# A change to a kernel

A Trainium2 kernel in raw Bass. Each change is traced through the code before it is run; then its result is given, and at the end why.

## The inputs

From the reference program:

~~~python
D_MODEL = 1024
BATCH = 1
SEQ = 1024
DEPTH = 2
HEAD_DIM = 64
N_MIXERS = 4
HEADS_PER_MIXER = D_MODEL // (N_MIXERS * HEAD_DIM)
GROUP_WIDTH = HEADS_PER_MIXER * HEAD_DIM
MIX_WIDTH = N_MIXERS * GROUP_WIDTH
BLOCK = 128
NORM_EPS = 1e-6
MLA_Q_RANK = 192
MLA_KV_RANK = 128
MLA_NOPE = 32
MLA_ROPE = 32
MLA_V = HEAD_DIM
ROPE_BASE = 10000.0
DILATED_PAIRS = ((128, 1), (512, 4), (2048, 16))
DIL_ALIGN = BLOCK * 16
SWA_WINDOW = 128
SWA_KV_HEADS = 2
SWA_GROUP = HEADS_PER_MIXER // SWA_KV_HEADS
N_GROUPS = 4
EXPERTS_PER_GROUP = 8
N_EXPERTS = N_GROUPS * EXPERTS_PER_GROUP
TOP_K = 2
D_EXPERT = 256
EXPERT_BLOCK = 128
IN_SPLITS = (MLA_Q_RANK, MLA_KV_RANK, MLA_ROPE, 3 * GROUP_WIDTH, 3 * GROUP_WIDTH, HEADS_PER_MIXER, GROUP_WIDTH, 2 * SWA_KV_HEADS * HEAD_DIM)
IN_WIDTH = sum(IN_SPLITS)
kernel_name = 'hybrid_headgroup_mla_dilated_fox_swa_hmoe'
_drawn_inputs = setup_inputs
def setup_inputs(seed: int = 0) -> dict:
    key = jax.random.key(seed)
    ks = jax.random.split(key, 20)
    def nrm(k, shape, scale):
        return jax.random.normal(k, shape, jnp.float32) * scale
    def gain(k, shape):
        return 1.0 + 0.02 * jax.random.normal(k, shape, jnp.float32)
    H = HEADS_PER_MIXER
    return {
        'x': nrm(ks[0], (BATCH, SEQ, D_MODEL), 1.0),
        'norm1_g': gain(ks[1], (DEPTH, D_MODEL)),
        'w_in': nrm(ks[2], (DEPTH, D_MODEL, IN_WIDTH), D_MODEL ** -0.5),
        'mla_gcq': gain(ks[3], (DEPTH, MLA_Q_RANK)),
        'mla_gckv': gain(ks[4], (DEPTH, MLA_KV_RANK)),
        'mla_wuq': nrm(ks[5], (DEPTH, MLA_Q_RANK, H * (MLA_NOPE + MLA_ROPE)), MLA_Q_RANK ** -0.5),
        'mla_wukv': nrm(ks[6], (DEPTH, MLA_KV_RANK, H * (MLA_NOPE + MLA_V)), MLA_KV_RANK ** -0.5),
        'qk_gq': gain(ks[7], (DEPTH, N_MIXERS, HEAD_DIM)),
        'qk_gk': gain(ks[8], (DEPTH, N_MIXERS, HEAD_DIM)),
        'fox_bf': 2.0 + 0.5 * jax.random.normal(ks[9], (DEPTH, H), jnp.float32),
        'sink': nrm(ks[10], (DEPTH, H), 0.5),
        'w_o': nrm(ks[11], (DEPTH, MIX_WIDTH, D_MODEL), 0.5 * MIX_WIDTH ** -0.5),
        'norm2_g': gain(ks[12], (DEPTH, D_MODEL)),
        'w_rg': nrm(ks[13], (DEPTH, D_MODEL, N_GROUPS), D_MODEL ** -0.5),
        'b_rg': nrm(ks[14], (DEPTH, N_GROUPS), 0.01),
        'w_re': nrm(ks[15], (DEPTH, D_MODEL, N_EXPERTS), D_MODEL ** -0.5),
        'b_re': nrm(ks[16], (DEPTH, N_EXPERTS), 0.01),
        'w1': nrm(ks[17], (DEPTH, N_EXPERTS, D_MODEL, D_EXPERT), D_MODEL ** -0.5),
        'w3': nrm(ks[18], (DEPTH, N_EXPERTS, D_MODEL, D_EXPERT), D_MODEL ** -0.5),
        'w2': nrm(ks[19], (DEPTH, N_EXPERTS, D_EXPERT, D_MODEL), D_EXPERT ** -0.5),
    }
def setup_inputs(seed=0):
    import zlib
    import numpy as np
    out = dict(_drawn_inputs(seed))
    spreads = {}
    factors = {'norm1_g': 2.763,
     'mla_gcq': 6.918,
     'mla_gckv': 5.742,
     'qk_gq': 3.596,
     'qk_gk': 4.575,
     'sink': 8.0}
    for name, (base, spread) in spreads.items():
        noise = np.random.default_rng([zlib.crc32(name.encode()), seed]).standard_normal(out[name].shape)
        drawn = base * np.exp(spread * noise) if base else spread * noise
        out[name] = jnp.asarray(drawn.astype(out[name].dtype))
    for name, factor in factors.items():
        out[name] = (out[name] * factor).astype(out[name].dtype)
    return out
~~~

## The kernel

This version passes the check below. Parts that the changes do not touch are left out, as marked.

~~~python
from contextlib import ExitStack
import concourse.bass as bass
from concourse import mybir
ALU = mybir.AluOpType
ACT = mybir.ActivationFunctionType
AX = mybir.AxisListType
F32 = mybir.dt.float32
I32 = mybir.dt.int32
U32 = mybir.dt.uint32
P = 128
EPS = 1e-6
NEG = -1e30
HD = 64
HEADS = 4
MIXERS = 4
NQR, NKV, NROPE, NNOPE = 192, 128, 32, 32
GW = HEADS * HD
START_LOADS, START_LATE = 16 * 2, 16 * 2
CHUNKS = (352, 384, 384, 384, 388, 512)
AUG = HD + 2
BIG = 1e30
class Signal:
    def __init__(self, sem, per_pass):
        self.sem, self.per_pass = sem, per_pass
    def at(self, done, k):
        return done * self.per_pass + k
def trunk(nc, ins, consts, scratch, out):
    x_in = ins["x"]
    _, SEQ, D = x_in.shape
    L = ins["w_in"].shape[0]
    NT = SEQ // P
    KT = D // P
    E = ins["w1"].shape[1]
    F = ins["w1"].shape[3]
    NG = ins["w_rg"].shape[2]
    PER = E // NG
    R = NG + E
# ... lines 38 to 46 left out
    with ctx:
# ... lines 48 to 52 left out
        r_win = sb("r_win", [P, KT * W1D])
        r_tile = sb("r_tile", [P, 8 * SEQ])
        bank_pairs = [ctx.enter_context(nc.psum_tensor(f"banks{b}", [P, 1024], F32)) for b in range(4)]
        banks = [bank_pairs[b // 2][:, 512 * (b % 2):512 * (b % 2) + 512] for b in range(8)]
        fixed = sb("fixed", [P, 4 * P + E + 2 * NT * (NROPE // 2)])
        ident, ones, upto, before = (fixed[:, n * P:(n + 1) * P] for n in range(4))
        iota = fixed[:, 4 * P:4 * P + E]
# ... lines 60 to 71 left out
        route_b = sb("route_b", [P, R])
# ... lines 73 to 81 left out
        gates = sb("gates", [P, NT, 2])
        base_row = sb("base_row", [P, NT, 2])
        rel = sb("rel", [P, NT, 2])
# ... lines 85 to 91 left out
        s.ins = ins
        s.KT = KT
        s.NT = NT
        s.NG = NG
        s.R = R
# ... lines 97 to 99 left out
        s.r_win = r_win
# ... lines 101 to 107 left out
        s.route_b = route_b
        s.next_layer = {e.engine: e.alloc_register("next_layer") for e in (nc.sync, nc.scalar)}
        project_sems = project_signals(s)
        with nc.Block() as block:
            @block.sync
            def _(sp):
                sp.dma_start(fixed[:, :], consts["fixed"]).then_inc(start_loads.sem, 16)
                for j in range(2):
                    sp.dma_start(r_tile[:, j * D:(j + 1) * D], x_f[j * P:(j + 1) * P]).then_inc(
                        project_sems.x[j].sem, 16)
                sp.wait_ge(start_sets.sem, 1)
                sp.dma_start(table.rearrange("(p c) o -> p (c o)", p=P), zeros_i).then_inc(start_loads.sem, 16)
                sp.wait_ge(project_sems.small.sem, project_sems.small.per_pass)
                load_w_in(sp, s, project_sems, 0)
                sp.dma_start(out_f, x_f).then_inc(start_late.sem, 16)
                sp.dma_start(tokid[:, :], consts["tokid"]).then_inc(start_late.sem, 16)
            @block.scalar
            def _(act):
                act.wait_ge(start_sets.sem, 2)
                load_tables(act, s, project_sems, 0)
            @block.vector
            def _(dve):
                nc.vector.memset(zeros_i, 0).then_inc(start_sets.sem, 1)
                nc.vector.memset(eps[:, :], EPS)
                nc.vector.memset(never[:, :], NEG)
                nc.vector.memset(gain_raw[:, :], 1.0)
                nc.vector.memset(gain_qk[:, :], 1.0)
                nc.vector.memset(gain_lat[:, :], 1.0)
                nc.vector.memset(junk[:, :], 0.0).then_inc(start_sets.sem, 1)
        s.project_sems = project_sems
        s.D = D
        s.E = E
        s.F = F
        s.PER = PER
# ... lines 142 to 144 left out
        s.base_row = base_row
        s.before = before
# ... lines 147 to 153 left out
        s.gates = gates
        s.ident = ident
        s.iota = iota
# ... lines 157 to 164 left out
        s.rel = rel
# ... lines 166 to 191 left out
        with nc.Fori(0, L) as layer:
            project(nc, s, project_sems, layer)
# ... lines 194 to 199 left out
        with nc.Block() as block:
            @block.sync
            def _(sp):
                for w_in in project_sems.w_in:
                    sp.wait_ge(w_in.sem, 16 * (L + 1))
                sp.wait_ge(project_sems.small.sem, project_sems.small.at(L, project_sems.small.per_pass))
class Shared:
    pass
def bcast(ap, shape):
    return ap.to_broadcast(shape)
def w_in_chunk(s, c):
    return s.r_win[:, s.KT * s.coff[c]:s.KT * (s.coff[c] + CHUNKS[c])].rearrange("p (k n) -> p k n", k=s.KT)
def layer_tables(s, layer):
    ins = s.ins
    gq, gk = ins["qk_gq"][layer], ins["qk_gk"][layer]
    cq, ck = ins["mla_gcq"][layer], ins["mla_gckv"][layer]
    tabs = [(s.gain1[:, :], ins["norm1_g"][layer].rearrange("(p k) -> p k", k=s.KT)),
# ... lines 217 to 219 left out
    for n, gain in enumerate((gq, gk)):
        tabs.append((s.gain_a[:, HEADS * n:HEADS * (n + 1), :],
                     bcast(gain[0].partition_broadcast(P).unsqueeze(1), [P, HEADS, HD])))
        tabs.append((s.gain_raw[0:HD, MIXERS * n + 1:MIXERS * (n + 1)].unsqueeze(2),
                     gain[1:MIXERS].rearrange("m (p o) -> p m o", o=1)))
    for dst, name in ((s.sink_b, "sink"), (s.fox_b, "fox_bf")):
        tabs.append((dst[:, :], ins[name][layer].partition_broadcast(P)))
    return tabs
def late_tables(s, layer):
    return [(s.gain2[:, :], s.ins["norm2_g"][layer].rearrange("(p k) -> p k", k=s.KT)),
            (s.route_b[:, 0:s.NG], s.ins["b_rg"][layer].partition_broadcast(P)),
            (s.route_b[:, s.NG:s.R], s.ins["b_re"][layer].partition_broadcast(P))]
# ... lines 232 to 239 stand in the diff
    sig = s.counted
    NT = s.NT
    g = Shared()
    g.w_in = [sig(f"w_in_loaded{c}", 16) for c in range(len(CHUNKS))]
    g.small = sig("layer_tables_loaded", 16 * len(layer_tables(s, 0)))
    g.late = sig("late_tables_loaded", 16 * 3)
# ... lines 246 to 251 left out
    g.mm = sig("projected", 6 * NT)
# ... lines 253 to 257 left out
    g.lo = sig("latentT_ready", 3 * NT)
# ... lines 259 to 263 left out
    g.wl = sig("expand_weights_loaded", 0)
    g.gq = sig("gain_tables_ready", 1)
    return g
def project(nc, s, g, layer):
    P_, NT, KT = P, s.NT, s.KT
    D = s.D
# ... lines 270 to 281 left out
    w_l = s.w_lat
    bk = s.banks
    ins = s.ins
    def blockfn(block):
        @block.sync
        def _(sp):
            sp.wait_ge(s.start_late.sem, START_LATE)
            with sp.Fori(0, NT // 2 - 1) as i:
                for j in range(2):
                    sp.wait_ge(g.uT.sem, g.uT.at(layer, 2 * (2 * i + j + 1)))
                    sp.dma_start(x_t[j], s.out_f[bass.ds((2 * i + 2 + j) * P, P)]).then_inc(g.x[j].sem, 16)
        @block.tensor
        def _(pe):
            def transpose_x(i, j):
                pe.wait_ge(g.x[j].sem, g.x[j].at(layer, 16 * (i + 1)))
                xs = x_t[j].rearrange("p (q k) -> p k q", k=KT)
                for k in range(KT):
                    mm = pe.transpose(bk[3 + k // 4][:, (k % 4) * P:(k % 4 + 1) * P], xs[:, k, :], s.ident[:, :])
                mm.then_inc(g.xT.sem, 1)
            def tile(i, j, last):
                t = 2 * i + j
                def chunk(c):
# ... lines 304 to 312 left out
                    for k in range(KT):
                        mm = pe.matmul(bk[b][:, 0:CHUNKS[c]], uT[j][:, k, :], w_ch[c][:, k, :],
                                       start=(k == 0), stop=(k == KT - 1))
                    mm.then_inc(g.mm.sem, 1)
# ... lines 317 to 323 left out
                for n, (a, b) in enumerate(((0, 128), (128, 192), (192, 320))):
                    mm = pe.transpose(bk[5][0:b - a, n * P:(n + 1) * P], lat[j][:, a:b], s.ident[:, :])
                mm.then_inc(g.lT.sem, 1)
                chunk(4)
                chunk(5)
                pe.wait_ge(g.lo.sem, g.lo.at(layer, 3 * t + 3))
                pe.wait_ge(g.wl.sem, layer * 48 + 48)
                pe.wait_ge(g.ao.sem, g.ao.at(layer, 4 * t + 1))
                pe.matmul(bk[6][:, 0:GW], latT[j][:, 0, :], w_l[:, 0:GW], start=True, stop=False)
                pe.matmul(bk[6][:, 0:GW], latT[j][0:64, 1, :], w_l[0:64, GW:2 * GW], start=False, stop=True)
                pe.matmul(bk[7][:, 0:384], latT[j][:, 2, :], w_l[:, 2 * GW:2 * GW + 384],
# ... lines 335 to 339 left out
                tile(i, 1, False)
            tile(NT // 2 - 1, 0, False)
            tile(NT // 2 - 1, 1, True)
        @block.scalar
        def _(act):
            act.dma_start(w_l[:, 0:GW], ins["mla_wuq"][layer][0:128]).then_inc(g.wl.sem, 16)
            act.dma_start(w_l[0:64, GW:2 * GW], ins["mla_wuq"][layer][128:192]).then_inc(g.wl.sem, 16)
            act.dma_start(w_l[:, 2 * GW:2 * GW + 384], ins["mla_wukv"][layer]).then_inc(g.wl.sem, 16)
            for dst, src in late_tables(s, layer):
                act.dma_start(dst, src).then_inc(g.late.sem, 16)
            act.wait_ge(g.small.sem, g.small.at(layer, g.small.per_pass))
            def square_x(i, j):
                t = 2 * i + j
                act.wait_ge(g.x[j].sem, g.x[j].at(layer, 16 * (i + 1)))
                nc.scalar.activation(uT_flat[j], x_t[j], ACT.Square, scale=D ** -0.5,
# ... lines 355 to 358 left out
            def tile(i, j, last):
                t = 2 * i + j
                def evac(c):
                    n = 6 * j + c
                    b = n % 3
                    act.wait_ge(g.mm.sem, g.mm.at(layer, 6 * t + c + 1))
                    if c == 0:
                        act.wait_ge(g.x_r.sem, g.x_r.at(layer, t + 1))
                        dst = lat[j]
                    elif c < 3:
                        dst = pm[1][:, t, (c - 1) * 384:c * 384]
                    elif c < 5:
                        dst = pm[2][:, t, (c - 3) * 384:(c - 2) * 384]
                    else:
                        dst = pm[3][:, t, :]
# ... lines 374 to 393 left out
                for n in range(3):
                    q = 64 if n == 1 else P
                    nc.scalar.activation(latT[j][0:q, n, :], bk[5][0:q, n * P:(n + 1) * P], ACT.Copy,
                                         scale=s.gain_lat[0:q, n:n + 1]).then_inc(g.lo.sem, 1)
# ... lines 398 to 408 left out
        def _(dve):
# ... lines 410 to 459 left out
        def _(pool):
# ... lines 461 to 491 left out
PAIRS = MIXERS * HEADS // 2
# ... lines 493 to 519 left out
    steps = [Step(i, nt) for i in range(2 * nt * PAIRS)]
# ... lines 521 to 532 left out
    ring = [("qk", (0, q)) for q in range(8)]
# ... lines 534 to 541 left out
def attend_signals(s):
    sig = s.counted
    NT = s.NT
    steps, _ = plan_steps(NT)
# ... lines 546 to 554 left out
    g.causal = sig("causal_table_loaded", 16)
# ... lines 556 to 560 left out
    g.lg = sig("logits_done", n)
# ... lines 562 to 570 left out
    g.on = sig("heads_normalised", HEADS * MIXERS)
# ... lines 572 to 574 left out
def attend(nc, s, g, layer):
    NT, SEQ = s.NT, s.SEQ
    bk, pm = s.banks, s.pm
    w = s.r_win
    steps, issued = plan_steps(NT)
    ring = plan_ring(steps)
# ... lines 581 to 591 left out
    negmax, den, sinkexp, rden = (
        w[:, 18496 + 32 * n:18528 + 32 * n].rearrange("p (a b) -> p a b", a=HEADS) for n in range(4))
    causal = s.w_lat[:, 0:SEQ]
# ... lines 595 to 610 left out
    with nc.Block() as block:
        @block.sync
        def _(sp):
            sp.dma_start(causal, s.consts["causal"]).then_inc(g.causal.sem, 16)
            for m in (1, 3):
                if m == 3:
                    sp.wait_ge(g.on.sem, g.on.at(layer, 2 * HEADS))
                    sp.dma_start(s.w_o, s.ins["w_o"][layer].rearrange("(k p) n -> p k n", p=P)).then_inc(g.wo.sem, 16)
                for h in range(HEADS):
                    if h >= 2 or m == 3:
                        pair = 2 * m + h // 2
                        sp.wait_ge(g.mx.sem, g.mx.at(layer, 2 * NT * pair))
                    src, n = (s.consts["dilated"][h], SEQ) if m == 1 else (s.consts["window"][h], 2 * P)
                    sp.dma_start(bias[h % 2][:, 0:n], src).then_inc(g.bias[h % 2].sem, 16)
        @block.tensor
        def _(pe):
# ... lines 627 to 633 left out
            def transpose_heads(pair, q):
                j, a, half = q // 4, q // 2 % 2, q % 2
                K = AUG if pair // 2 == 2 else HD
                wait_alone(pe, s, g.stage.sem, g.stage.at(layer, stages_done(pair, j)))
                bank = bank_for(("qk", (pair, q)))
                for t in range(4):
                    mm = pe.transpose(bank[0:K, t * P:(t + 1) * P], (qs, ks)[a][j][:, 4 * half + t, 0:K],
                                      s.ident[:, :])
                mm.then_inc(g.qkt.sem, 1)
            def transpose_mix(pair, half):
                pe.wait_ge(g.on.sem, g.on.at(layer, 2 * pair + 2))
                bank = bank_for(("mix", (pair, half)))
                for t in range(4):
                    mm = pe.transpose(bank[:, t * P:(t + 1) * P], o_s[:, 4 * half + t, :], s.ident[:, :])
                mm.then_inc(g.ot.sem, 1)
            def logits(st):
                K = AUG if st.m == 2 else HD
                pe.wait_ge(g.qko.sem, g.qko.at(layer, 8 * st.pair + 4 * st.j + 4))
                used = {st.bank + c // 512 for c, _ in st.blocks}
                before = [x.i for x in steps[:st.i] if used & {x.bank + c // 512 for c, _ in x.blocks}]
                if before:
                    pe.wait_ge(g.mx.sem, g.mx.at(layer, before[-1] + 1))
                q = 2 * (st.pair % 2) + st.j
                for c, cw in st.blocks:
                    mm = pe.matmul(bk[st.bank + c // 512][:, 0:cw], qT[q][0:K, st.qb * P:(st.qb + 1) * P],
                                   kT[q][0:K, st.k0 + c:st.k0 + c + cw], start=True, stop=True)
                mm.then_inc(g.lg.sem, 1)
            def transpose_weights(st):
                pe.wait_ge(g.ex.sem, g.ex.at(layer, st.i + 1))
                for c, cw in st.blocks:
                    bank = bank_for(("w2" if c else "w", st.i))
                    for b in range(0, cw, P):
                        at = st.at + c + b
                        mm = pe.transpose(bank[:, b:b + P], weights[:, at:at + P], s.ident[:, :])
                    mm.then_inc(g.pt.sem, 1)
            def values(st):
# ... lines 670 to 672 left out
                v0 = 384 + HD * (st.head // 2) if st.window else 2 * GW + HD * st.head
                for b in range(0, st.nk, P):
                    if b == 512:
                        pe.wait_ge(g.pd.sem, g.pd.at(layer, seconds(st)))
                    mm = pe.matmul(bk[6 + st.j][:, st.qb * HD:(st.qb + 1) * HD], pT[st.i % 2][:, b:b + P],
                                   pm[st.m][:, (st.k0 + b) // P, v0:v0 + HD], start=(b == 0),
                                   stop=(b == st.nk - P))
                mm.then_inc(g.pv.sem, 1)
            for q in range(8):
                transpose_heads(0, q)
            pe.wait_ge(g.fxd.sem, g.fxd.at(layer, 3))
            ls = s.fox[:, 3]
            pe.matmul(bk[6][:, 0:NT * HEADS], s.upto[:, :], ls.rearrange("p t h -> p (t h)"),
                      start=True, stop=False)
            for t in range(NT - 1):
                left = NT - 1 - t
                mm = pe.matmul(bk[6][:, (t + 1) * HEADS:NT * HEADS], s.ones[:, :],
                               bcast(ls[:, t:t + 1, :], [P, left, HEADS]),
                               start=False, stop=(t == NT - 2))
            mm.then_inc(g.fxp.sem, 1)
            pe.wait_ge(g.fxo.sem, g.fxo.at(layer, 2))
            for st in steps:
                for i in issued[st.i]:
                    logits(steps[i])
                if mix_half(st) is not None:
                    transpose_mix(st.pair - 1, mix_half(st))
                if qk_group(st) is not None:
                    transpose_heads(st.pair + 1, qk_group(st))
                transpose_weights(st)
                if st.i > 0:
                    values(steps[st.i - 1])
            values(steps[-1])
            for half in range(2):
                transpose_mix(PAIRS - 1, half)
        @block.scalar
        def _(act):
# ... lines 709 to 716 left out
            def exponentials(st):
                act.wait_ge(g.ng.sem, g.ng.at(layer, st.i + 1))
                x = weights[:, st.at:st.at + st.nk]
                nc.scalar.activation(x, x, ACT.Exp, bias=negmax[:, st.slot, st.qb:st.qb + 1],
                                     accum_out=den[:, st.slot, st.qb:st.qb + 1]).then_inc(g.ex.sem, 1)
# ... lines 722 to 735 left out
        def _(dve):
# ... lines 737 to 739 left out
            nc.vector.tensor_tensor(s.fox[:, 0], s.fg[:, :, :], bcast(s.fox_b[:, :].unsqueeze(1), [P, NT, HEADS]),
                                    ALU.add).then_inc(g.fxd.sem, 1)
            def scale_head(pair, j):
                m, h = pair // 2, 2 * (pair % 2) + j
                kv = pair % 2 if m == 3 else h
                for dst, col, r in ((qs[j], HD * h, 8 * m + h), (ks[j], GW + HD * kv, 8 * m + HEADS + kv)):
                    nc.vector.tensor_tensor(dst[:, :, 0:HD], pm[m][:, :, col:col + HD],
                                            bcast(s.rs[:, :, r:r + 1], [P, NT, HD]),
                                            ALU.mult).then_inc(g.stage.sem, 1)
# ... lines 749 to 752 left out
            def evac_heads(pair, q):
                j, a, half = q // 4, q // 2 % 2, q % 2
                m = pair // 2
                K = AUG if m == 2 else HD
                dve.wait_ge(g.qkt.sem, g.qkt.at(layer, 8 * pair + q + 1))
                nc.vector.tensor_scalar(
                    (qT, kT)[a][2 * (pair % 2) + j][0:K, 512 * half:512 * half + 512],
                    bk[ring_bank(("qk", (pair, q)))][0:K, :],
                    s.gain_qk[0:K, MIXERS * a + m:MIXERS * a + m + 1], None, ALU.mult).then_inc(g.qko.sem, 1)
            def bias_and_max(st):
# ... lines 763 to 765 left out
                wait_alone(dve, s, g.lg.sem, g.lg.at(layer, st.i + 1))
                behind = [x.i for x in steps[:st.i] if x.at < st.at + st.nk and st.at < x.at + x.nk]
                ahead_of = [x for x in range(len(steps)) if st.i in issued[x]][0]
                if behind and behind[-1] >= ahead_of:
                    wait_alone(dve, s, g.pt.sem, g.pt.at(layer, last_group(steps[behind[-1]])))
# ... lines 771 to 777 left out
                nc.vector.tensor_scalar(negmax[:, st.slot, st.qb:st.qb + 1], s.rowmax[:, st.i % 2:st.i % 2 + 1],
                                        floor, -1.0, ALU.max, ALU.mult).then_inc(g.ng.sem, 1)
# ... lines 780 to 784 left out
            def normalise(pair, turn):
# ... lines 786 to 789 left out
                if m == 3:
                    dve.wait_ge(g.sk.sem, g.sk.at(layer, 2 * (pair % 2) + turn + 1))
                    nc.vector.tensor_tensor(den[:, slot, :], den[:, slot, :], sinkexp[:, slot, :],
                                            ALU.add).then_inc(g.dn.sem, 1)
                    dve.wait_ge(g.dn.sem, g.dn.at(layer, dn_done(pair, turn) - 1))
                nc.vector.reciprocal(rden[:, slot, :], den[:, slot, :]).then_inc(g.dn.sem, 1)
                dve.wait_ge(g.dn.sem, g.dn.at(layer, dn_done(pair, turn)))
                nc.vector.tensor_tensor(o_s[:, :, HD * j:HD * (j + 1)],
                                        bk[6 + j][:, :].rearrange("p (t c) -> p t c", c=HD),
                                        bcast(rden[:, slot, :].unsqueeze(2), [P, NT, HD]),
                                        ALU.mult).then_inc(g.on.sem, 1)
# ... lines 801 to 804 left out
            dve.wait_ge(g.rt.sem, g.rt.at(layer, 1))
            nc.vector.reciprocal(s.rs[:, :, :], s.rs[:, :, :]).then_inc(g.rsr.sem, 1)
            dve.wait_ge(g.rsr.sem, g.rsr.at(layer, 1))
            scale_head(0, 0)
            scale_head(0, 1)
            for q in range(8):
                evac_heads(0, q)
            dve.wait_ge(g.fxa.sem, g.fxa.at(layer, 3))
            dve.wait_ge(g.fxd.sem, g.fxd.at(layer, 1))
            nc.vector.tensor_scalar(s.fox[:, 3], s.fox[:, 0], 0.0, None, ALU.min).then_inc(g.fxd.sem, 1)
            dve.wait_ge(g.fxd.sem, g.fxd.at(layer, 2))
            nc.vector.tensor_tensor(s.fox[:, 3], s.fox[:, 3], s.fox[:, 2], ALU.subtract).then_inc(g.fxd.sem, 1)
            dve.wait_ge(g.fxp.sem, g.fxp.at(layer, 1))
            flat = bk[6][:, 0:NT * HEADS].rearrange("p (t h) -> p t h", h=HEADS)
            nc.vector.tensor_copy(pos_cum, flat).then_inc(g.fxo.sem, 1)
            nc.vector.tensor_scalar(neg_cum, flat, -1.0, None, ALU.mult).then_inc(g.fxo.sem, 1)
            dve.wait_ge(g.causal.sem, g.causal.at(layer, 16))
            dve.wait_ge(g.fxo.sem, g.fxo.at(layer, 2))
            for st in steps:
                for i in issued[st.i]:
                    bias_and_max(steps[i])
                if st.pair + 1 < PAIRS and st.k in (2, 3):
                    scale_head(st.pair + 1, st.k - 2)
                if mix_half(st) is not None:
                    evac_mix(st.pair - 1, mix_half(st))
                if qk_group(st) is not None:
                    evac_heads(st.pair + 1, qk_group(st))
# ... lines 832 to 843 left out
def over_pairs(eng, n, body, peeled=1):
    for i in range(peeled):
        body(i)
    with eng.Fori(peeled, n - 1) as i:
        body(i)
# ... lines 849 to 854 stand in the diff
    half = 16 * NT // 2
    g = Shared()
    g.wr = sig("router_weights_loaded", 32)
# ... lines 858 to 864 left out
    g.r = sig("h_scale_ready", NT)
    g.xn = sig("normed_ready", NT)
# ... lines 867 to 873 stand in the diff
    bk, pairs, ins = s.banks, s.bank_pairs, s.ins
    w = s.r_proj
# ... lines 876 to 878 left out
    mt = [a.rearrange("p (k n) -> p k n", k=KT) for a in mt_flat]
    x_t, xn_t = pair_of(10240, 1024), pair_of(14336, 1024)
    xnT = [a.rearrange("p (k n) -> p k n", k=KT) for a in pair_of(16384, 1024)]
# ... lines 882 to 887 stand in the diff
        return dram[bass.ds((2 * i + j) * P, P)]
    with nc.Block() as block:
        @block.sync
        def _(sp):
            sp.dma_start(w_r[:, :, 0:NG], ins["w_rg"][layer].rearrange("(p k) n -> p k n", k=KT)).then_inc(
                g.wr.sem, 16)
            sp.dma_start(w_r[:, :, NG:R], ins["w_re"][layer].rearrange("(p k) n -> p k n", k=KT)).then_inc(
                g.wr.sem, 16)
            def body(i):
                for j in range(2):
# ... lines 898 to 908 stand in the diff
        def _(pe):
            def project_tile(i, j):
                t = 2 * i + j
                pe.wait_ge(g.mt.sem, g.mt.at(layer, t + 1))
                for c in range(2):
                    for k in range(KT):
# ... lines 915 to 942 stand in the diff
                for j in range(2):
                    t = 2 * i + j
                    wait_alone(act, s, g.h.sem, g.h.at(layer, t + 1))
                    if not first(i):
                        wait_alone(act, s, g.xs[j].sem, g.xs[j].at(layer, 16 * i))
                    nc.scalar.activation(xn_t[j], h_of(i, j), ACT.Square, scale=D ** -0.5,
                                         accum_out=s.rx[:, j, 0:1]).then_inc(g.sq.sem, 1)
                    act.wait_ge(g.sq.sem, g.sq.at(layer, t + 1))
                    nc.scalar.activation(s.rx[:, j, 1:2], s.rx[:, j, 0:1], ACT.Sqrt,
# ... lines 952 to 962 stand in the diff
                    dve.wait_ge(g.wo.sem, g.wo.at(layer, t + 1))
                    dve.wait_ge(g.x[j].sem, g.x[j].at(layer, 16 * (i + 1)))
                    nc.vector.tensor_tensor(h_of(i, j), pairs[j][:, :], x_t[j], ALU.add).then_inc(g.h.sem, 1)
                    if not (isinstance(i, int) and i == NP - 1):
                        stage_mix(i + 1, j)
                    dve.wait_ge(g.rt.sem, g.rt.at(layer, t + 1))
                    nc.vector.reciprocal(s.rx[:, j, 2:3], s.rx[:, j, 1:2]).then_inc(g.r.sem, 1)
                    dve.wait_ge(g.xt.sem, g.xt.at(layer, t + 1))
                    for half in range(2):
                        nc.vector.tensor_tensor(
# ... lines 973 to 985 stand in the diff
    g.v = sig("routing_vector_steps", 0)
    g.e = sig("routing_exps", 2)
# ... lines 988 to 990 left out
def route(nc, s, g, layer):
    NT, NG, PER, E = s.NT, s.NG, s.PER, s.E
    bk, lg, t_ = s.banks, s.lg, s.r_proj
    at = [0]
    def take(*shape, dt=F32):
        n = 1
        for x in shape:
            n *= x
        a = t_[:, at[0]:at[0] + n]
        at[0] += n
        if dt is not F32:
            a = a.bitcast(dt)
        if len(shape) == 2:
# ... lines 1004 to 1081 stand in the diff
            nc.scalar.activation(ed, d, ACT.Exp).then_inc(g.e.sem, 1)
        @block.tensor
        def _(pe):
            pe.wait_ge(g.v.sem, g.v.at(layer, g.m_at))
            pe.matmul(bk[0][:, 0:NT * E], s.before[:, :], mm_.rearrange("p t e -> p (t e)"), start=True, stop=False)
            for t in range(NT - 1):
                mm = pe.matmul(bk[0][:, (t + 1) * E:NT * E], s.ones[:, :],
                               bcast(mm_[:, t:t + 1, :], [P, NT - 1 - t, E]), start=False, stop=(t == NT - 2))
            mm.then_inc(g.p.sem, 1)
            for t in range(NT):
                mm = pe.matmul(bk[1][:, 0:E], s.ones[:, :], mm_[:, t, :], start=(t == 0), stop=(t == NT - 1))
            mm.then_inc(g.p.sem, 1)
        @block.gpsimd
        def _(pool):
            wait_alone(pool, s, g.v.sem, g.v.at(layer, g.slots_at))
            for t in range(NT):
                for k in range(2):
                    nc.gpsimd.indirect_dma_start(
# ... lines 1100 to 1106 stand in the diff
    eng.reg_add(reg, reg, 1)
    eng.reg_alu(reg, reg, s.L - 1, ALU.min)
    return eng.snap(reg, min_val=0, max_val=s.L - 1)
def wait_alone(eng, s, sem, value):
    reg = s.wait_value[eng.engine]
    eng.reg_mov(reg, value)
    value = eng.snap(reg)
    eng.wait_ge(s.start_sets.sem, 1)
    eng.wait_ge(sem, value)
def expert_signals(s):
    sig = s.counted
    E, NT = s.E, s.NT
# ... lines 1119 to 1124 left out
    g.xo = sig("tokensT_ready", 2 * E)
# ... lines 1126 to 1139 left out
def experts(nc, s, g, layer, rnd):
    NT, KT, E, F, D = s.NT, s.KT, s.E, s.F, s.D
    bk, pairs, ins = s.banks, s.bank_pairs, s.ins
    w = s.r_proj
    at = [0]
# ... lines 1145 to 1160 left out
    NP = E // 2
# ... lines 1162 to 1166 left out
    with nc.Block() as block:
        @block.sync
        def _(sp):
# ... lines 1170 to 1177 left out
            def body(i):
# ... lines 1179 to 1196 left out
        def _(pool):
# ... lines 1198 to 1216 left out
        def _(pe):
            done = count(pe)
            def transpose_tokens(i, j):
                pe.wait_ge(g.gx[j].sem, g.gx[j].at(done, 16 * (i + 1)))
                xs = xg[j].rearrange("p (q k) -> p k q", k=KT)
                for k in range(KT):
                    mm = pe.transpose(bk[k // 4][:, (k % 4) * P:(k % 4 + 1) * P], xs[:, k, :], s.ident[:, :])
                mm.then_inc(g.xt.sem, 1)
            def expert_rows(i, j):
# ... lines 1226 to 1231 left out
                for c in range(2):
                    for k in range(F // P):
                        mm = pe.matmul(bk[6 + c][:, :], hidT[j][:, k, :], w2[j][:, k, 512 * c:512 * c + 512],
                                       start=(k == 0), stop=(k == F // P - 1))
                mm.then_inc(g.ym.sem, 1)
            def body(i):
                for j in range(2):
# ... lines 1239 to 1243 left out
                    for k in range(KT):
                        mm = pe.matmul(bk[2 + j][:, 0:2 * F], xT[j][:, k, :], w13[j][:, k, :], start=(k == 0),
# ... lines 1246 to 1310 left out
            def step(n, ins):
                ins.then_inc(g.ci.sem, 1)
                wait_alone(dve, s, g.ci.sem, g.ci.at(done, n))
# ... lines 1314 to 1341 left out
    mult = sum(((dist >= 0) & (dist <= w) & (dist % dl == 0)).astype(np.float64)
               for w, dl in ((128, 1), (512, 4), (2048, 16)))
# ... lines 1344 to 1357 left out
def kernel(**inputs):
# ... lines 1359 to 1362 left out
    arrays, ins, consts = {}, {}, {}
# ... lines 1364 to 1366 left out
        ins[name] = nc.dram_tensor("in_" + name, a.shape, F32, kind="ExternalInput").ap()
    seq, d = inputs["x"].shape[1:]
    n_exp = inputs["w1"].shape[1]
    for name, a in tables(seq, n_exp).items():
        arrays["table_" + name] = a
        consts[name] = nc.dram_tensor("table_" + name, a.shape, mybir.dt.from_np(a.dtype), kind="ExternalInput").ap()
    scratch = {
        "xn": nc.dram_tensor("normed", (seq, d), F32, kind="Internal").ap(),
        "y": nc.dram_tensor("expert_rows", (n_exp * P, d), F32, kind="Internal").ap(),
        "table": nc.dram_tensor("slot_tokens", (seq * n_exp, 1), I32, kind="Internal").ap(),
# ... lines 1377 to 1380 left out
~~~

## The check

Each version is built for the chip and then run in the instruction-level simulator with its race detector on. The run must end, and the outputs must be finite and agree with the reference within bounds. A version can fail by a data race, a semaphore race, a deadlock, NaN or inf, wrong values, a read of memory that it has not written, or a refusal by the build. The simulator fills memory that was never written with NaN and refuses most reads of bytes that still belong to an earlier tile.

## Change 1, to the kernel above

~~~diff
--- before.py
+++ after.py
@@ -232,8 +232,8 @@
 def load_tables(act, s, g, layer):
     for dst, src in layer_tables(s, layer):
         act.dma_start(dst, src, allow_slow_non_contiguous=True).then_inc(g.small.sem, 16)
-def load_w_in(sp, s, g, layer):
-    for c in range(len(CHUNKS)):
+def load_w_in(sp, s, g, layer, chunks=range(len(CHUNKS))):
+    for c in chunks:
         src = s.ins["w_in"][layer].rearrange("(p k) n -> p k n", k=s.KT)[:, :, s.coff[c]:s.coff[c] + CHUNKS[c]]
         sp.dma_start(w_in_chunk(s, c), src).then_inc(g.w_in[c].sem, 16)
 def project_signals(s):
@@ -849,6 +849,7 @@
     body(n - 1)
 def first(i):
     return isinstance(i, int) and i == 0
+CHOICE_STEPS = 7
 def out_signals(s):
     sig = s.counted
     NT = s.NT
@@ -867,7 +868,8 @@
     g.xt = sig("normed_transposed", NT)
     g.xo = sig("normedT_ready", 2 * NT)
     g.lm = sig("router_logits_done", NT)
-    g.lo = sig("router_logits_out", NT)
+    g.lo = sig("router_logits_out", 2 * NT)
+    g.ch = sig("tile_choice_steps", CHOICE_STEPS * NT)
     return g
 def out_route(nc, s, g, layer):
     NT, KT, D, R, NG = s.NT, s.KT, s.D, s.R, s.NG
@@ -882,6 +884,12 @@
     w_r = w[:, 18432:18432 + KT * R].rearrange("p (k n) -> p k n", k=KT)
     s.lg = lg = w[:, 18720:18720 + NT * R].rearrange("p (t n) -> p t n", t=NT)
     NP = NT // 2
+    at = [18720 + NT * R]
+    def take(n, dt=F32):
+        at[0] += NT * n
+        return w[:, at[0] - NT * n:at[0]].bitcast(dt).rearrange("p (t n) -> p t n", t=NT)
+    s.gl, s.gm, s.em, s.gi, s.ei = take(8), take(8), take(8), take(8, U32), take(8, U32)
+    masked, other, gif = take(s.E), take(NG), take(1)
     def h_of(i, j):
         return s.r_tile[:, bass.ds((2 * i + j) * D, D)]
     def rows(dram, i, j):
@@ -898,11 +906,14 @@
                     if not first(i):
                         sp.wait_ge(g.h.sem, g.h.at(layer, 2 * i + j - 1))
                     sp.dma_start(x_t[j], rows(s.out_f, i, j)).then_inc(g.x[j].sem, 16)
+                if isinstance(i, int):
+                    n = min(i, 2)
+                    load_w_in(sp, s, s.project_sems, next_layer(sp, s, layer), range(2 * n, 2 * n + 2))
                 for j in range(2):
                     t = 2 * i + j
                     sp.wait_ge(g.xn.sem, g.xn.at(layer, t + 1))
                     sp.dma_start(rows(s.xn_dram, i, j), xn_t[j]).then_inc(g.xs[j].sem, 16)
-            over_pairs(sp, NP, body)
+            over_pairs(sp, NP, body, 2)
             for j in range(2):
                 wait_alone(sp, s, g.xs[j].sem, g.xs[j].at(layer, 16 * NP))
         @block.tensor
@@ -915,28 +926,33 @@
                         mm = pe.matmul(bk[2 * j + c][:, :], mt[j][:, k, :], s.w_o[:, k, 512 * c:512 * c + 512],
                                        start=(k == 0), stop=(k == KT - 1))
                 mm.then_inc(g.wo.sem, 1)
+            def router_logits(i, j):
+                t = 2 * i + j
+                pe.wait_ge(g.xo.sem, g.xo.at(layer, 2 * t + 2))
+                if not (first(i) and j == 0):
+                    pe.wait_ge(g.lo.sem, g.lo.at(layer, 2 * t))
+                for k in range(KT):
+                    mm = pe.matmul(bk[6][:, 0:R], xnT[j][:, k, :], w_r[:, k, :], start=(k == 0),
+                                   stop=(k == KT - 1))
+                mm.then_inc(g.lm.sem, 1)
             def body(i):
                 for j in range(2):
                     t = 2 * i + j
                     if not (isinstance(i, int) and i == NP - 1 and j == 1):
                         project_tile(i + j, 1 - j)
+                    if not (first(i) and j == 0):
+                        router_logits(i - (1 - j), 1 - j)
                     pe.wait_ge(g.xn.sem, g.xn.at(layer, t + 1))
                     xs = xn_t[j].rearrange("p (q k) -> p k q", k=KT)
                     for k in range(KT):
                         mm = pe.transpose(bk[4 + k // 4][:, (k % 4) * P:(k % 4 + 1) * P], xs[:, k, :], s.ident[:, :])
                     mm.then_inc(g.xt.sem, 1)
-                    pe.wait_ge(g.xo.sem, g.xo.at(layer, 2 * t + 2))
-                    if not (first(i) and j == 0):
-                        pe.wait_ge(g.lo.sem, g.lo.at(layer, t))
-                    for k in range(KT):
-                        mm = pe.matmul(bk[6][:, 0:R], xnT[j][:, k, :], w_r[:, k, :], start=(k == 0),
-                                       stop=(k == KT - 1))
-                    mm.then_inc(g.lm.sem, 1)
             s_wo = s.attend_sems.wo
             pe.wait_ge(s_wo.sem, s_wo.at(layer, 16))
             pe.wait_ge(g.wr.sem, g.wr.at(layer, 32))
             project_tile(0, 0)
-            over_pairs(pe, NP, body)
+            over_pairs(pe, NP, body, 2)
+            router_logits(NP - 1, 1)
         @block.scalar
         def _(act):
             def body(i):
@@ -952,11 +968,34 @@
                                          bias=s.eps[:, 0:1]).then_inc(g.rt.sem, 1)
                     wait_alone(act, s, g.r.sem, g.r.at(layer, t + 1))
                     nc.scalar.activation(xn_t[j], h_of(i, j), ACT.Copy, scale=s.rx[:, j, 2:3]).then_inc(g.xn.sem, 1)
+            load_tables(act, s, s.project_sems, next_layer(act, s, layer))
             over_pairs(act, NP, body)
         @block.vector
         def _(dve):
             def stage_mix(i, j):
                 nc.vector.tensor_scalar(mt_flat[j], h_of(i, j), 1.0, None, ALU.mult).then_inc(g.mt.sem, 1)
+            def choose(i, j):
+                t = 2 * i + j
+                v = nc.vector
+                n = [0]
+                def link(ins):
+                    n[0] += 1
+                    ins.then_inc(g.ch.sem, 1)
+                    wait_alone(dve, s, g.ch.sem, g.ch.at(layer, CHOICE_STEPS * t + n[0]))
+                wait_alone(dve, s, g.lm.sem, g.lm.at(layer, t + 1))
+                v.tensor_tensor(lg[:, t, :], bk[6][:, 0:R], s.route_b[:, :], ALU.add).then_inc(g.lo.sem, 1)
+                v.tensor_tensor(s.gl[:, t, 0:NG], bk[6][:, 0:NG], s.route_b[:, 0:NG], ALU.add).then_inc(g.lo.sem, 1)
+                wait_alone(dve, s, g.lo.sem, g.lo.at(layer, 2 * t + 2))
+                link(v.max(s.gm[:, t, :], s.gl[:, t, :]))
+                link(v.max_index(s.gi[:, t, :], s.gm[:, t, :], s.gl[:, t, :]))
+                link(v.tensor_copy(gif[:, t, :], s.gi[:, t, 0:1]))
+                link(v.tensor_scalar(other[:, t, :], s.iota[:, 0:NG], gif[:, t, :], -1.0, ALU.is_equal, ALU.add))
+                link(v.scalar_tensor_tensor(out=masked[:, t, :].rearrange("p (g e) -> p g e", g=NG),
+                                            in0=bcast(other[:, t, :].unsqueeze(2), [P, NG, s.PER]), scalar=BIG,
+                                            in1=lg[:, t, NG:R].rearrange("p (g e) -> p g e", g=NG),
+                                            op0=ALU.mult, op1=ALU.add))
+                link(v.max(s.em[:, t, :], masked[:, t, :]))
+                link(v.max_index(s.ei[:, t, :], s.em[:, t, :], masked[:, t, :]))
             def body(i):
                 for j in range(2):
                     t = 2 * i + j
@@ -973,13 +1012,14 @@
                             xnT[j][:, 4 * half:4 * half + 4, :], bk[4 + half].rearrange("p (k n) -> p k n", k=4),
                             bcast(s.gain2[:, 4 * half:4 * half + 4].unsqueeze(2), [P, 4, P]),
                             ALU.mult).then_inc(g.xo.sem, 1)
-                    dve.wait_ge(g.lm.sem, g.lm.at(layer, t + 1))
-                    nc.vector.tensor_tensor(lg[:, t, :], bk[6][:, 0:R], s.route_b[:, :], ALU.add).then_inc(
-                        g.lo.sem, 1)
+                    if not (first(i) and j == 0):
+                        choose(i - (1 - j), 1 - j)
             dve.wait_ge(s.project_sems.late.sem, s.project_sems.late.at(layer, 48))
             stage_mix(0, 0)
             stage_mix(0, 1)
-            over_pairs(dve, NP, body)
+            nc.vector.memset(s.gl[:, :, NG:8], NEG)
+            over_pairs(dve, NP, body, 2)
+            choose(NP - 1, 1)
 def route_signals(s):
     sig = s.counted
     g = Shared()
@@ -1004,78 +1044,60 @@
             a = a.rearrange("p (a b) -> p a b", a=shape[0])
         return a
     m0, m1, mm_ = take(NT, E), take(NT, E), take(NT, E)
-    pos, prod, masked = take(NT, E), take(NT, E), take(NT, E)
-    gl, gm, em = take(NT, 8), take(NT, 8), take(NT, 8)
-    gi, ei = take(NT, 8, dt=U32), take(NT, 8, dt=U32)
-    oh, dg, eg = take(NT, NG), take(NT, NG), take(NT, NG)
-    gif, pg, d, ed, den = take(NT, 1), take(NT, 1), take(NT, 1), take(NT, 1), take(NT, 1)
+    pos, prod = take(NT, E), [take(NT, E) for _ in range(2)]
+    gl, gm, em, ei = s.gl, s.gm, s.em, s.ei
+    dg, eg = take(NT, NG), take(NT, NG)
+    pg, d, ed, den = take(NT, 1), take(NT, 1), take(NT, 1), take(NT, 1)
     eif, slf = take(NT, 2), take(NT, 2)
     slots = take(NT, 2, dt=I32)
     cnt, cnti = take(1), take(1, dt=I32)
-    steps = 16 + 16 + 28
     with nc.Block() as block:
         g.v.per_pass = ROUTE_STEPS
-        @block.sync
-        def _(sp):
-            load_w_in(sp, s, s.project_sems, next_layer(sp, s, layer))
         @block.vector
         def _(dve):
             n = [0]
-            def link(ins):
+            def step(ins):
                 n[0] += 1
                 ins.then_inc(g.v.sem, 1)
-                wait_alone(dve, s, g.v.sem, g.v.at(layer, n[0]))
+                return n[0]
+            def link(ins):
+                wait_alone(dve, s, g.v.sem, g.v.at(layer, step(ins)))
                 return n[0]
             v = nc.vector
-            link(v.memset(gl[:, :, NG:8], NEG))
-            link(v.tensor_copy(gl[:, :, 0:NG], lg[:, :, 0:NG]))
-            for t in range(NT):
-                link(v.max(gm[:, t, :], gl[:, t, :]))
-                link(v.max_index(gi[:, t, :], gm[:, t, :], gl[:, t, :]))
-            g.dg_at = link(v.tensor_tensor(dg, gl[:, :, 0:NG], bcast(gm[:, :, 0:1], [P, NT, NG]), ALU.subtract))
-            link(v.tensor_copy(gif, gi[:, :, 0:1]))
-            link(v.tensor_tensor(oh, bcast(s.iota[:, 0:NG].unsqueeze(1), [P, NT, NG]),
-                                 bcast(gif, [P, NT, NG]), ALU.is_equal))
-            link(v.tensor_scalar(oh, oh, -1.0, BIG, ALU.add, ALU.mult))
-            for t in range(NT):
-                link(v.tensor_tensor(masked[:, t, :].rearrange("p (g e) -> p g e", g=NG),
-                                     lg[:, t, NG:NG + E].rearrange("p (g e) -> p g e", g=NG),
-                                     bcast(oh[:, t, :].unsqueeze(2), [P, NG, PER]), ALU.add))
-                link(v.max(em[:, t, :], masked[:, t, :]))
-                link(v.max_index(ei[:, t, :], em[:, t, :], masked[:, t, :]))
+            step(v.tensor_copy(eif, ei[:, :, 0:2]))
+            g.dg_at = step(v.tensor_tensor(dg, gl[:, :, 0:NG], bcast(gm[:, :, 0:1], [P, NT, NG]), ALU.subtract))
             g.d_at = link(v.tensor_tensor(d, em[:, :, 1:2], em[:, :, 0:1], ALU.subtract))
-            link(v.tensor_copy(eif, ei[:, :, 0:2]))
-            link(v.tensor_tensor(m0, bcast(s.iota[:, :].unsqueeze(1), [P, NT, E]),
+            step(v.tensor_tensor(m0, bcast(s.iota[:, :].unsqueeze(1), [P, NT, E]),
                                  bcast(eif[:, :, 0:1], [P, NT, E]), ALU.is_equal))
             link(v.tensor_tensor(m1, bcast(s.iota[:, :].unsqueeze(1), [P, NT, E]),
                                  bcast(eif[:, :, 1:2], [P, NT, E]), ALU.is_equal))
-            g.m_at = link(v.tensor_tensor(mm_, m0, m1, ALU.add))
-            dve.wait_ge(g.e.sem, g.e.at(layer, 1))
-            link(v.tensor_reduce(pg, eg, AX.X, ALU.add))
-            link(v.reciprocal(pg, pg))
-            dve.wait_ge(g.e.sem, g.e.at(layer, 2))
-            link(v.tensor_scalar(den, ed, 1.0, None, ALU.add))
-            link(v.reciprocal(den, den))
-            link(v.tensor_tensor(s.gates[:, :, 0:1], pg, den, ALU.mult))
-            link(v.tensor_tensor(s.gates[:, :, 1:2], s.gates[:, :, 0:1], ed, ALU.mult))
-            dve.wait_ge(g.p.sem, g.p.at(layer, 1))
+            g.m_at = step(v.tensor_tensor(mm_, m0, m1, ALU.add))
+            wait_alone(dve, s, g.p.sem, g.p.at(layer, 1))
             link(v.tensor_copy(pos, bk[0][:, 0:NT * E].rearrange("p (t e) -> p t e", t=NT)))
             for k, mk in enumerate((m0, m1)):
-                link(v.tensor_tensor(prod, mk, pos, ALU.mult))
-                link(v.tensor_reduce(s.rel[:, :, k:k + 1], prod, AX.X, ALU.add))
+                last = step(v.tensor_tensor(prod[k], mk, pos, ALU.mult))
+            wait_alone(dve, s, g.v.sem, g.v.at(layer, last))
+            step(v.tensor_reduce(s.rel[:, :, 0:1], prod[0], AX.X, ALU.add))
+            link(v.tensor_reduce(s.rel[:, :, 1:2], prod[1], AX.X, ALU.add))
             link(v.scalar_tensor_tensor(out=slf, in0=s.rel[:, :, :], scalar=float(E), in1=eif, op0=ALU.mult,
                                         op1=ALU.add))
-            g.slots_at = link(v.tensor_copy(slots, slf))
-            link(v.scalar_tensor_tensor(out=s.base_row[:, :, :], in0=eif, scalar=float(P), in1=s.rel[:, :, :],
+            g.slots_at = step(v.tensor_copy(slots, slf))
+            step(v.scalar_tensor_tensor(out=s.base_row[:, :, :], in0=eif, scalar=float(P), in1=s.rel[:, :, :],
                                         op0=ALU.mult, op1=ALU.add))
-            dve.wait_ge(g.p.sem, g.p.at(layer, 2))
+            wait_alone(dve, s, g.p.sem, g.p.at(layer, 2))
             link(v.tensor_reduce(cnt[0:1], bk[1][0:1, 0:E], AX.X, ALU.max))
             link(v.tensor_scalar(cnti[0:1], cnt[0:1], float(P - 1), None, ALU.add))
             link(v.tensor_scalar(s.nrounds[0:1, 0:1], cnti[0:1], 7, None, ALU.logical_shift_right))
+            wait_alone(dve, s, g.e.sem, g.e.at(layer, 2))
+            step(v.tensor_reduce(pg, eg, AX.X, ALU.add))
+            link(v.tensor_scalar(den, ed, 1.0, None, ALU.add))
+            step(v.reciprocal(pg, pg))
+            link(v.reciprocal(den, den))
+            link(v.tensor_tensor(s.gates[:, :, 0:1], pg, den, ALU.mult))
+            step(v.tensor_tensor(s.gates[:, :, 1:2], s.gates[:, :, 0:1], ed, ALU.mult))
             assert n[0] == ROUTE_STEPS, n[0]
         @block.scalar
         def _(act):
-            load_tables(act, s, s.project_sems, next_layer(act, s, layer))
             act.wait_ge(g.v.sem, g.v.at(layer, g.dg_at))
             nc.scalar.activation(eg, dg, ACT.Exp).then_inc(g.e.sem, 1)
             act.wait_ge(g.v.sem, g.v.at(layer, g.d_at))
@@ -1100,7 +1122,7 @@
                         out=s.table, out_offset=bass.IndirectOffsetOnAxis(ap=slots[:, t, k:k + 1], axis=0),
                         in_=s.tokid[:, t:t + 1], in_offset=None).then_inc(g.sc.sem, 16)
             wait_alone(pool, s, g.sc.sem, g.sc.at(layer, 32 * NT))
-ROUTE_STEPS = 68
+ROUTE_STEPS = 23
 def next_layer(eng, s, layer):
     reg = s.next_layer[eng.engine]
     eng.reg_mov(reg, layer)
~~~

### Trace

1. Hunks in order.
 - `load_w_in` gains `chunks`, default all six.
 - `CHOICE_STEPS = 7`; `g.lo` becomes 2·NT per layer; `g.ch` is new, 7·NT per layer.
 - `out_route` carves `gl, gm, em, gi, ei, masked, other, gif` from `r_proj` behind `lg`.
 - SP issues w_in chunks into `r_win` in peeled bodies; SP, PE and DVE peel 2 trips.
 - PE moves the router matmul (bank 6) one tile later as `router_logits`.
 - ACT issues `load_tables` in `out_route`.
 - DVE gains `choose` per tile, one tile late, plus a memset of `gl[:, :, NG:8]`.
 - `route` loses its group/expert choice, its SP block and its `load_tables`; `link` is split into `step` and `link`; `prod` becomes two buffers; `ROUTE_STEPS` goes 68 to 23.

2. Chunk coverage. NT=8, NP=4. `over_pairs(sp, NP, body, 2)` runs body(0), body(1), a loop with i=2, then body(3). `n = min(i, 2)` gives 0, 1, 2, so chunks 0-1, 2-3, 4-5; the loop trip issues none because i is not an int. All six are loaded once per layer, so each `w_in` semaphore still gains 16 and the tail wait `16 * (L + 1)` holds. `next_layer` redoes `reg_mov`, add and min on each call, ending in its own `snap`, and the value is used at once.

3. Is `r_win` free during `out_route`? Attend uses it (`w = s.r_win`), inside its own Block that has ended. `out_route` takes `w = s.r_proj`; `w_r` and `lg` come from it, and the printed pair offsets 10240 to 16384 sit just below `w_r` at 18432. The home of `s.w_o` is in an unprinted line. It needs 8192 floats per partition and is loaded while attend still works in `r_win`, with `negmax` and its companions up to 18624 of 8·2404 = 19232 floats. Its load waits for `2 * HEADS` normalised heads, that is, for mixers 0 and 1 to be finished, which fits the projected values rather than `r_win`. No printed line contradicts the move.

4. Tables on ACT. `layer_tables` targets gain1, gain_lat, gain_a, gain_raw, sink_b and fox_b. `out_route` reads `gain2` and `route_b`, which belong to `late_tables`, loaded in `project` and waited for through `late.at(layer, 48)`. The sink and fox tables are read in attend, which is over. `small` gains the same count per layer, and `project` waits for the full count. No clash.

5. Space in `r_proj`. `at` starts at 18720 + 8·36 = 19008. Five 64-float takes reach 19328, `masked` 19584, `other` 19616, `gif` 19624. The size of `r_proj` is in a left-out line. The projected buffers are 768, 768, 768 and 512 wide by 8 tiles, 22528 floats, if they all lie there; the sum then fits. `route` takes from offset 0: eight or so 256-float arrays at most, far below 18720, so `lg`, `gl`, `gm`, `em` and `ei` survive into it.

6. PE order by hand. Body(0) j=0: project tile 1, no logits, transpose tile 0. j=1: project tile 2, `router_logits(0, 0)` (xo ≥ 2, no lo wait), transpose tile 1. Body(1) j=0: `router_logits(0, 1)`, t=1, xo ≥ 4, lo ≥ 2. Loop i=2 j=0: `router_logits(1, 1)`, t=3, xo ≥ 8, lo ≥ 6. Body(3) j=1 does t=6; the tail does t=7 with xo ≥ 16, lo ≥ 14. Each tile appears once, giving `lm` 8.

7. Can transpose t overwrite banks 4 and 5 while DVE still reads tile t-1? The preceding `router_logits` for t-1 waits xo ≥ 2t, both halves of t-1. Bank 6: logits t waits lo ≥ 2t, both reads of tile t-1 finished. `xnT[j]` rewritten at t was last read by logits t-2, and `choose(t-2)`, which DVE ran at the end of tile t-1, waited `lm` ≥ t-1. All three close.

8. Deadlock? At tile t DVE waits xt t+1. PE needs before it: `project_tile(t+1)` with mt ≥ t+2, staged by DVE at tile t-1; logits t-1 with xo ≥ 2t (tile t-1) and lo ≥ 2(t-1), from `choose(t-2)` at tile t-1. The xn it needs comes from h and r of tile t, both earlier in DVE's tile t. `choose(t-1)` needs `lm` t, issued by PE before transpose t. No cycle. SP's and ACT's added DMAs carry no waits.

9. The memset of `gl` has no increment: is `v.max` ordered behind it? The Trainium skill's VectorE page warns that DRAIN does not make a same-engine read-after-write safe. Here `choose` first executes `wait_alone(... g.lo.at(layer, 2 * t + 2))`, on increments by DVE instructions issued after the memset. VectorE's queue is strict FIFO per the PSUM page, and the start block already leans on a later memset's increment (`start_sets` ≥ 2) before a DMA rewrites `gain_raw`. Many instructions and waits also lie between. The padding columns 4-7 are written before `max` reads all 8.

10. The chain in `choose`: max, max_index, copy, tensor_scalar, scalar_tensor_tensor, max, max_index: seven links, each waiting `7t + n`. This matches `CHOICE_STEPS`. Arithmetic: `(iota == g) - 1` is 0 or -1; times 1e30 plus the logit gives the logit or about -1e30. The old form gave the same. `s.iota`, `s.E`, `s.PER` and `BIG` exist before use.

11. Operand legality. Each PSUM read has one PSUM input. The scalar pair is a `[P, 1]` fp32 pointer and an immediate; `max` reads 8 and 32 elements. All operands start at partition 0. In the loop trip the offsets are register-held, as `lg[:, t, :]` was before. A register-held pointer scalar `gif[:, t, :]` is new in the printed lines; the Trainium skill does not say it is refused.

12. Route steps. eif 1, dg 2, d 3 (link), m0 4, m1 5 (link), mm_ 6, pos 7 (link), prods 8 and 9, wait 9, rel 10 and 11 (link), slf 12 (link), slots 13, base_row 14, cnt 15, cnti 16, nrounds 17 (links), pg 18, den 19 (link), reciprocals 20 and 21 (link), gates 22 (link) and 23. Total 23, so the assertion holds. `eif` is read at 4 after the wait for 3. `prod[1]` is covered by the wait for 9. Reciprocal of `pg` at 20 follows the wait for 19. `slots` is read by Pool after 13. Both exps are awaited with e ≥ 2, and ACT needs only 2 and 3, so nothing circles. `gates` 23 is closed by the Block end.

13. ACT's WAR on `xn_t[j]`: Square at t+2 waits h t+3, which DVE issues after its own xt t+1 wait. The order is unchanged by the shift.

14. Weighing: no fault was found. The riskiest new access is the early w_in write into `r_win`, closed by attend's Block ending and `w = s.r_proj`; next is the memset, closed by the `lo` wait. Residual doubt rests on the unprinted home of `w_o`, the size of `r_proj` and the dynamic pointer scalar. The forecast is a pass.

Verdict before the run: it passes the check (chance of passing: 83 in 100).

### Result

The version failed with a data race.

~~~text
RaceCondition: Single-core race (core 0)
WRITE(r_win) without proper synchronization with prior op WRITE(r_win) that updates w_in_loaded4 to 32, but this WRITE only waited on w_in_loaded4 >= 16. Both are SDMA packets (numbered per (queue, engine) ring, over the whole run, in the order their producers registered them): prior is packets on HWDGE queue of SP (qSPDynamicHW) engines 0,1,2,3,4,5,6,7,8,9,10,11,12,13,14,15 (#44 on engine 0); current is packets on HWDGE queue of SP (qSPDynamicHW) engines 0,1,2,3,4,5,6,7,8,9,10,11,12,13,14,15 (#50 on engine 0): same ring (engine 0), but no packet from #44 up to (not including) #50 carries DMB  [cut]
Prior Instruction I-8993 :  SP DMACopy out=[dt.float32@r_win_set+12032:[[19232, 128], [388, 8], [1, 388]], R64[SP_bcreg0_lo:SP_bcreg0_hi]] in=[dt.float32@in_w_in_set:R[SP_tmp_8991][[2404, 1024], [1, 1], [1, 388]], R64[SP_bcreg0_lo:SP_bcreg0_hi]] queue=qSPDynamicHW mode=Copy oob_is_err=True cce_op=AluOpType.bypass single_packet=False ant_dge_precooked=False  update:S[w_in_loaded4]+=16
Current Instruction I-9028 :  SP DMACopy out=[dt.float32@r_win_set+12032:[[19232, 128], [388, 8], [1, 388]], R64[SP_bcreg0_lo:SP_bcreg0_hi]] in=[dt.float32@in_w_in_set:R[SP_tmp_9026][[2404, 1024], [1, 1], [1, 388]], R64[SP_bcreg0_lo:SP_bcreg0_hi]] queue=qSPDynamicHW mode=Copy oob_is_err=True cce_op=AluOpType.bypass single_packet=False ant_dge_precooked=False  update:S[w_in_loaded4]+=16
~~~

## Trying a fix

The message names two SP writes of chunk 4 in `r_win`. The prior one, #44 on engine 0, brings `w_in_loaded4` to 32; the current one, #50, waited only for 16. The message is cut after DMB. Six packets apart fits one trip: chunk 4, chunk 5, two `xn_t` stores, two `x_t` loads, chunk 4 again. So the single trip of `eng.Fori(2, 3)` likely hands `body` a plain Python 2. `isinstance(i, int)` is then true there, and `min(i, 2)` gives 2 both for that trip and for `body(3)`. The added `if isinstance(i, int):` in SP's body set this off. A repair has to issue each chunk once per layer, whatever type the trip's index has. Waiting instead would keep a needless load and an excess count. The other printed `isinstance` tests also compare a value.

~~~diff
--- before.py
+++ after.py
@@ -907,5 +907,5 @@
                         sp.wait_ge(g.h.sem, g.h.at(layer, 2 * i + j - 1))
                     sp.dma_start(x_t[j], rows(s.out_f, i, j)).then_inc(g.x[j].sem, 16)
-                if isinstance(i, int):
+                if isinstance(i, int) and (i < 2 or i == NP - 1):
                     n = min(i, 2)
                     load_w_in(sp, s, s.project_sems, next_layer(sp, s, layer), range(2 * n, 2 * n + 2))
~~~

With `NP` = 4 only bodies 0, 1 and 3 issue chunks, giving 0-1, 2-3 and 4-5 once each, whether the middle index is a register or an integer. Each `w_in` semaphore gains 16 per layer, as the tail wait expects. No space or wait is added. The remaining risk is a fault beyond the stopped run, in the last `choose` calls or in the shortened chain of `route`; their counts and waits add up when recounted, so a pass is likely. Chance of passing: 85 in 100.

The patched version passed the check.

The run confirms that the double load is gone and that the check finds no further fault behind it; the patched version was not run on a chip. The code of `Fori` is not printed, but the patched test differs from the old one only for a plain int 2, so the pass also bears out that the one-trip loop hands its body such an int. The patch cures the fault and adds no order. It gives up only the issue of chunks 4 and 5 one body earlier: they now go out in `body(3)`. Testing `i != NP - 2` would be another way to skip the surplus load.

## Why change 1 failed

The rule is the race detector's: a second write of the same bytes must be ordered behind the first, and issuing both on one ring does not do that. Before the change `route` held the only `load_w_in` of a layer's body, outside any loop over tiles, so each chunk was written once per layer. The waits of `project` for the chunks must stand in lines left out.

Both loads copy the same layer, so the overlap alone leaves equal bytes. The surplus increments remain a real weakness: the DMA page of the Trainium skill says that a count shared by two DMAs in flight can be reached before either has landed. Whether a chip would then read stale weights is unclear (not run).

The trace in hindsight. Step 2 went wrong: "the loop trip issues none because i is not an int. All six are loaded once per layer". It assumed that `Fori` always yields a register value. It named the loop's only trip, i = 2, but never asked what a loop of one trip hands its body. The count of one load per chunk hung wholly on that type test. Testing the other case would have shown `w_in_loaded4` gaining 32 per layer against the tail's `16 * (L + 1)`.

Step 11 repeats the assumption: "In the loop trip the offsets are register-held" likely does not hold for the loops with two peeled bodies. Step 14 named the early write into `r_win` as the riskiest, but looked only at attend's use and never at a second load of the same chunk. The patched version passed with the rest of the change in place, so none of its other doubts showed as a fault in the check.

To carry over. When a change peels loop trips and lets `isinstance(i, int)` decide which bodies issue a DMA, count the trips left in the loop, and check that each chunk still loads once if a one-trip loop hands its body a plain int.
